# A change to a kernel

A Trainium2 kernel in raw Bass. Each change is traced through the code before it is run; then its result is given, and at the end why.

## The inputs

From the reference program:

~~~python
D_MODEL = 1024
BATCH = 1
SEQ = 512
DEPTH = 1
GDN_HEADS = 4
GDN_HEAD_DIM = 128
GDN_WIDTH = GDN_HEADS * GDN_HEAD_DIM
CONV_WIDTH = 4
CHUNK = 64
SWA_HEADS = 8
SWA_HEAD_DIM = 64
SWA_WIDTH = SWA_HEADS * SWA_HEAD_DIM
DILATED_PATTERNS = ((128, 1), (512, 4), (2048, 16))
NUM_BUCKETS = 32
MAX_DISTANCE = 2048
MIX_WIDTH = GDN_WIDTH + SWA_WIDTH
IN_SIZES = (GDN_WIDTH, GDN_WIDTH, GDN_WIDTH, GDN_WIDTH, GDN_HEADS, GDN_HEADS,
            SWA_WIDTH, SWA_WIDTH, SWA_WIDTH)
IN_COLS = sum(IN_SIZES)
D_FF = ((-(-8 * D_MODEL // 3)) + 255) // 256 * 256
RMS_EPS = 1e-6
DEPTH_2 = 2
GRID_W = 64
CTX_LEN = 256
HEAD_DIM = 64
Q_BLOCK = 128
ROPE_THETA = 10000.0
EPS = 1e-6
MIX_HALF = D_MODEL // 2
NA_HEADS = MIX_HALF // HEAD_DIM
NA_WIN_R = 8
NA_WIN_C = 16
DA_VDIM = 2 * HEAD_DIM
DA_HEADS = MIX_HALF // DA_VDIM
GQA_Q_HEADS = MIX_HALF // HEAD_DIM
GQA_KV_HEADS = GQA_Q_HEADS // 4
HY_WIDTH = MIX_HALF
HY_EMB_DIM = 33
HY_FILTER_ORDER = 64
HY_FAST_DECAY = 0.3
def setup_inputs(seed=0):
    out = dict(first_inputs(seed))
    for name, value in second_inputs(seed + 1).items():
        if name != "x":
            out[name + "_2"] = value
    return out
def setup_inputs(seed=0):
    import zlib
    import numpy as np
    out = dict(_drawn_inputs(seed))
    spreads = {}
    factors = {'ffn_conv_b_2': 7.279,
     'na_q_gain_2': 8.0,
     'na_k_gain_2': 8.0,
     'na_rpb_2': 64.0,
     'da_q_gain_2': 8.0,
     'da_k_gain_2': 8.0,
     'da_lambda_q1_2': 6.789,
     'da_lambda_k1_2': 5.757,
     'da_lambda_q2_2': 8.0,
     'da_lambda_k2_2': 8.0,
     'da_subln_gain_2': 4.798,
     'gqa_q_gain_2': 8.0,
     'gqa_k_gain_2': 8.0,
     'hy_conv_b_2': 4.462,
     'hy_b2_2': 2.732,
     'hy_freq_2': 8.0}
    for name, (base, spread) in spreads.items():
        noise = np.random.default_rng([zlib.crc32(name.encode()), seed]).standard_normal(out[name].shape)
        drawn = base * np.exp(spread * noise) if base else spread * noise
        out[name] = jnp.asarray(drawn.astype(out[name].dtype))
    for name, factor in factors.items():
        out[name] = (out[name] * factor).astype(out[name].dtype)
    return out
~~~

## The kernel

This version passes the check below. Parts that the changes do not touch are left out, as marked.

~~~python
import concourse.bass as bass
import numpy as np
from concourse import mybir
from concourse.alu_op_type import AluOpType as ALU
from contextlib import ExitStack
F32 = mybir.dt.float32
R32 = mybir.dt.float32r
ACT = mybir.ActivationFunctionType
AX = mybir.AxisListType
P = 128
D = 1024
DT = D // P
S = 512
# ... lines 14 to 18 left out
HD = 64
CHUNK = 64
PAIRS = S // P
GH = 4
DECAYS = slice(32, 32 + GH)
GATES = 32 + GH
GRID_W = 64
# ... lines 26 to 57 left out
CONSTS = [("levels", 10 * CHUNK), ("ident", P), ("ones", P), ("ones_d", P), ("heads64", P), ("heads128", P),
          ("later", P), ("upto", P), ("na_mask", GRID_W), ("cos", S), ("sin", S)]
CCOL = {}
_at = 0
for _name, _n in CONSTS:
    CCOL[_name] = (_at, _n)
    _at += _n
NCONST = _at
# ... lines 66 to 76 stand in the diff
    ("w_diff_qk", 8), ("w_diff_v", 4), ("w_na_qk", 8), ("w_na_v", 4), ("w_out_e", 8), ("w_ffn2", FFN_UNITS),
    ("w_gqa", 6), ("w_hy", 12), ("w_out_o", 8), ("w_ffn3", FFN_UNITS),
]
FIRST = {}
UNITS = 0
for _name, _n in STREAM:
    FIRST[_name] = UNITS
    UNITS += _n
ADA = 6 * DT
BEGUN = ["w_dil_qk", "w_ffn1", "w_diff_qk", "w_ffn2", "w_gqa", "w_out_o", "w_ffn3"]
HALVED = {FIRST[name] + SPLITS: n for n, name in enumerate(BEGUN)}
class Serial:
    def __init__(self, eng, own):
        self.eng, self.own, self.n, self.at, self.per = eng, own, 0, None, 0
    def enter(self, at, per):
        self.at, self.per, self.begin = at, per, self.n
# ... lines 93 to 95 left out
        self.at = None
def link(e, ins):
    e.n += 1
    ins.then_inc(e.own, 1)
    e.eng.wait_ge(e.own, e.n if e.at is None else e.at * e.per + (e.n - e.per))
class Core:
    def __init__(self, nc, ctx, dram):
        self.nc, self.ctx, self.dram = nc, ctx, dram
        self.at = nc.sbuf_base + (-nc.sbuf_base) % 32
# ... lines 105 to 130 left out
        self.at = levels_at + (-levels_at) % 32
# ... lines 132 to 138 left out
        self.small = self.place("small", 128)
        self.ps = ctx.enter_context(nc.psum_tensor("ps", [P, 8 * 512], F32))
# ... lines 141 to 155 left out
    def over(self, at, name, cols, dtype=F32):
# ... lines 157 to 161 left out
    def sem(self, name):
        if name not in self.sems:
            self.sems[name] = self.ctx.enter_context(self.nc.semaphore(name))
        return self.sems[name]
    def bank(self, b, n=512, off=0):
        return self.ps[:, b * 512 + off:b * 512 + off + n]
# ... lines 168 to 179 left out
    def after(self, eng, stage):
        eng.wait_ge(self.vector_stages, STAGES.index(stage) + 1)
        eng.wait_ge(self.scalar_stages, STAGES.index(stage) + 1)
    def slot_ready(self, eng, u, loop=None):
        more = 0 if loop is None else loop[0] * (16 * loop[1] // SLOTS)
        eng.wait_ge(self.slot_landed[u % SLOTS], more + 16 * (u // SLOTS + 1))
def stage_end(k, eng, sem, stage):
    eng.sem_inc(sem, 1)
    k.after(eng, stage)
# ... lines 189 to 193 left out
def split_ahead(k, s, upto):
    upto = min(upto, UNITS)
    for u in range(k.u_next, upto):
# ... lines 197 to 199 left out
        rest = slice(HALF if u in HALVED else 0, D)
# ... lines 201 to 277 left out
    before, blocks, n = VALUES[name]
# ... lines 279 to 281 left out
    for at in range(first, blocks, 2):
# ... lines 283 to 288 left out
NORMS = ["norm1", "mix1_post", "norm2", "ffn1_post", "mod_a0", "mod_f0", "mod_a1", "mod_f1"]
LOWERED = ["norm1", "norm2", "mod_a0", "mod_f0", "mod_a1", "mod_f1"]
def norms_before(name):
    return NORMS.index(name)
def keep_warm(k, pe, bank, times):
    for _ in range(times):
        pe.matmul(k.bank(bank), k.const("ident"), k.consts[:, WARM_COL:WARM_COL + 512], start=True, stop=True)
GATHERED = ["norm1", "mix1_post", "ffn1_post", "mod_f0", "mod_a1", "mod_f1"]
# ... lines 297 to 321 left out
        last = pe.matmul(k.bank(6, 1, b), sq[:, buf, b * P:(b + 1) * P], k.const("ones_d")[:, 0:1],
                         start=first and b == 0, stop=end, skip_group_check=True)
    return last
def norm_spread(k, pe, name, n):
    pe.wait_ge(k.sem("norm_inverted"), norms_before(name) + 1)
    for b in range(n // P):
        last = pe.matmul(k.ps[:, 2048 + b * P:2048 + (b + 1) * P], k.small[:, 104 + b:105 + b].broadcast_to([P, P]),
# ... lines 329 to 331 left out
    keep_warm(k, pe, 7, 3)
# ... lines 333 to 363 left out
def norm_rstd(k, v, name, part):
    before = sum(2 if other.startswith("mod_") and other != "mod_f1" else 1 for other in NORMS[:norms_before(name)])
    v.eng.wait_ge(k.sem("norm_spread"), before + part + 1)
    return k.ps[:, 2048:2048 + S] if part == 0 else k.ps[:, 2048 + S:2048 + T]
def modulate_vector(k, v, name, layer, shift0, lo, n):
    c0, bufs, parts = DT * LOWERED.index(name), (k.sq[:, 0, 0:n], k.sq[:, 1, 0:n], k.probs[:, 0, 0:n]), norm_parts(n)
    def lower(t):
        v.eng.wait_ge(k.sem("norm_hi"), c0 + t + 1)
        for q, (a, b) in enumerate(parts):
            ins = v.eng.scalar_tensor_tensor(lo[:, t, a:b], bufs[t % 3][:, a:b], k.mod[:, layer, shift0 + t, q:q + 1],
                                             k.h_hi[:, t, a:b].bitcast(F32), ALU.add, ALU.subtract)
        ins.then_inc(k.sem("norm_lo"), 1)
    for t in range(DT):
        for q, (a, b) in enumerate(parts):
# ... lines 378 to 385 left out
def modulate_scalar(k, s, name, layer, shift0, n, weight):
    c0, bufs = DT * LOWERED.index(name), (k.sq[:, 0, 0:n], k.sq[:, 1, 0:n], k.probs[:, 0, 0:n])
    for t in range(DT):
        s.eng.wait_ge(k.sem("norm_scaled"), c0 + t + 1)
        for q, (a, b) in enumerate(norm_parts(n)):
# ... lines 391 to 396 left out
        for to, at in ((a, a + HD // 2), (a + HD // 2, a)):
# ... lines 398 to 404 left out
class Projection:
# ... lines 406 to 417 left out
    def tensor(self, pe, lo, ready=None):
        k, n = self.k, self.tiles
        for i, events in enumerate(self.slots):
# ... lines 421 to 445 left out
    def scalar(self, s):
        k, n = self.k, self.tiles
        def square(i):
# ... lines 449 to 452 left out
            src = k.ps[:, 1024 * (i % 3):1024 * (i % 3) + size] if i < n else x
# ... lines 454 to 458 left out
        def keep(i):
            x = self.jobs[i][0]
            size = x.shape[-1]
            src = k.ps[:, 1024 * (i % 3):1024 * (i % 3) + size]
# ... lines 463 to 469 left out
        for i, events in enumerate(self.slots):
# ... lines 471 to 477 left out
            for j in events:
# ... lines 479 to 483 left out
                s.eng.activation(k.probs[:, j % 2, 0:size], k.ps[:, 6 * 512:6 * 512 + size], ACT.Sqrt,
                                 bias=k.par(eps), scale=factor).then_inc(self.rooted, 1)
# ... lines 486 to 511 left out
class PairAttention:
    def __init__(self, k, pairs, third, before=None):
# ... lines 514 to 522 left out
        self.wide = [sum(it["keys"].shape[-1] > S for it in pairs[:p]) for p in range(len(pairs) + 1)]
        count, N = dict(self.first), len(pairs)
        self.chunks, self.use, self.freed = {}, {}, []
        for p in range(N + 1):
            if p < N:
                it = pairs[p]
                total, self.chunks[p] = it["blocks"] * (1 if it["joined"] else 2), []
                for c, a in enumerate(range(0, total, 4)):
# ... lines 531 to 538 left out
        self.last = dict(pairs=self.nth(N), parted=self.first["parted"] + self.wide[N], mixed=self.first["mixed"] + joined,
                         scaled=self.first["scaled"] + 2 * N - joined, chunks=count["chunks"], act=count["act"], dve=count["dve"])
    def nth(self, p):
        return self.first["pairs"] + p
    def score_at(self, p, h):
        base = 1536 * (p % 2)
        return base if h == 0 else base + (768 if self.pairs[p]["keys"].shape[-1] > S else 512)
    def probs(self, p, h):
        n = self.pairs[p]["keys"].shape[-1]
        return self.sets[p % 3][:, h * n:(h + 1) * n]
    def probs_turned(self, p, a, b):
        at = 2 * T * (p % 2)
        return self.k.pair_turned[:, at + a * P:at + b * P]
    def small(self, p, first, h):
        at = first + 2 * (p % 2) + h
# ... lines 554 to 559 left out
    def score(self, pe, p):
        k, it = self.k, self.pairs[p]
        n = it["keys"].shape[-1]
# ... lines 563 to 567 left out
        for a in range(0, n, CTX):
# ... lines 569 to 571 left out
            for h in range(2):
                r, at = slice(HD * h, HD * h + HD), self.score_at(p, h)
                last = pe.matmul(k.ps[:, at + a:at + b], it["q"][r], it["keys"][r, a:b], start=True, stop=True)
# ... lines 575 to 579 left out
        for _, use, a, b, _, _ in self.chunks[p][first:end]:
# ... lines 581 to 590 left out
    def sum(self, pe, p):
        k, it, use = self.k, self.pairs[p], self.use[p]
# ... lines 593 to 596 left out
        for b, val in enumerate(it["values"]):
            if it["joined"]:
                last = pe.matmul(k.ps[:, out:out + P], val, self.probs_turned(p, b, b + 1), start=b == 0, stop=b == n - 1)
# ... lines 600 to 641 left out
    def vector(self, v, between=None):
# ... lines 643 to 652 left out
        def largest(p, h):
            it, n, at = self.pairs[p], self.pairs[p]["keys"].shape[-1], self.score_at(p, h)
            if it["bias"] is None:
                v.eng.tensor_reduce(self.small(p, 0, h), k.ps[:, at:at + n], AX.X, ALU.max, negate=True).then_inc(self.maxed, 1)
# ... lines 657 to 704 left out
def plain_norm_vector(k, v, name, gain, lo):
    rstd = norm_rstd(k, v, name, 0)
    c0 = DT * LOWERED.index(name)
    def lower(t):
        v.eng.wait_ge(k.sem("norm_hi"), c0 + t + 1)
        v.eng.tensor_tensor(lo[:, t, 0:S], k.sq[:, t % 2, 0:S], k.h_hi[:, t, 0:S].bitcast(F32),
                            ALU.subtract).then_inc(k.sem("norm_lo"), 1)
# ... lines 712 to 790 left out
        k, at = self.k, ADA * self.ada + n
# ... lines 792 to 809 left out
        k, at = self.k, ADA * self.ada + n
# ... lines 811 to 826 left out
        for scale in (8, 32):
# ... lines 828 to 831 left out
def load_condition(k, eng, place=None):
# ... lines 833 to 868 left out
def ffn_scalar(f, s):
    k, n = f.k, f.n
    for c, (m0, nm) in enumerate(CHUNKS):
# ... lines 872 to 877 left out
        def up(it, static):
            for a in range(2):
# ... lines 880 to 887 left out
                if f.layer is None:
                    s.eng.activation(tmp, k.ps[:, g:g + n], ACT.Silu).then_inc(f.act, 1)
                else:
                    s.eng.activation(tmp, k.ps[:, g:g + n], ACT.Identity, bias=k.params[:, bass.ds(m + f.b, 1)],
                                     scale=k.params[:, bass.ds(m * 3 + (f.w + 1), 1)]).then_inc(f.lin, 1)
# ... lines 893 to 925 left out
def ffn_vector(f, v):
    k, n = f.k, f.n
    for c, (m0, nm) in enumerate(CHUNKS):
        u = f.u0 + f.off(c)
        def up(it, static):
            for a in range(2):
# ... lines 932 to 950 left out
                v.eng.tensor_tensor(tmp[:, 0:n], tmp[:, 0:n], k.ps[:, val:val + n], ALU.mult).then_inc(f.hidden, 1)
                v.eng.wait_ge(f.upper, m + (f.tiles + 1))
                v.eng.tensor_tensor(k.hid_lo[:, it * 2 + a, 0:n], tmp[:, 0:n], k.hid_hi[:, it * 2 + a, 0:n].bitcast(F32),
                                    ALU.subtract).then_inc(f.ready, 1)
# ... lines 955 to 994 left out
def gdn_views(k):
# ... lines 996 to 1007 left out
    b["tt"] = k.view(k.h_flat, 0, 16, CHUNK)
    b["attn"] = k.view(k.h_flat, 2048, 16, CHUNK)
    b["am"] = k.view(k.mix_flat, 0, 16, CHUNK)
    b["state"] = k.view(k.probs_t, 0, GH, P)
# ... lines 1012 to 1018 left out
def pair(q, keys, values, out, bias=None, factor=None):
    return dict(q=q, keys=keys, values=values, blocks=len(values), out=out, bias=bias, factor=factor,
                joined=factor is not None)
def dil_pairs(k):
    q, key, val, bias = dil_views(k)
    out = []
    for t in range(4):
        for i in range(4):
            n = (i + 1) * P
            blk = slice(i * P, n)
            out.append(pair(q[:, t, blk], key[:, t, 0:n], [val[:, b, t * P:(t + 1) * P] for b in range(i + 1)],
                            k.mix[:, 4 + t, blk][:, ::-1], bias=[bias[:, 2 * t + h, S - n:S] for h in range(2)]))
# ... lines 1031 to 1035 left out
def na_pairs(k):
    q, key, val = attn_views(k)
    bias, out = [b.rearrange("p r n -> p (r n)") for b in na_bias(k)], []
    for t in range(4):
        for i in (4, 5, 0, 1, 2, 3):
            vals = [val[:, b, t * P:(t + 1) * P] for b in range(6)]
            blk, at = slice(i * P, (i + 1) * P), (6 - 2 * i) * GRID_W
            if i < 4:
                out.append(pair(q[:, t, blk], key[:, t, 0:T], vals, k.mix[:, t, blk][:, ::-1],
                                bias=[bias[2 * t + h][:, at:at + S] for h in range(2)]))
            else:
                out.append(pair(q[:, t, blk], key[:, t, S:T], vals[4:], k.mix[:, t, blk][:, ::-1],
# ... lines 1048 to 1058 left out
def diff_pairs(k):
    q, key, val = attn_views(k)
    out = []
    for t in range(4):
        vals = [val[:, b, t * P:(t + 1) * P] for b in range(6)]
        for i in range(6):
            blk = slice(i * P, (i + 1) * P)
            out.append(pair(q[:, t, blk], key[:, t, 0:T] if i < 4 else key[:, t, S:T], vals if i < 4 else vals[4:],
                            k.mix[:, 4 + t, blk], factor=k.small[:, 116:117]))
# ... lines 1068 to 1095 left out
def gqa_project_tensor(k, pe):
    v0, evac = FIRST["w_gqa"], k.sem("gqa_evac")
    squares, summed, rooted, normed = k.sem("head_squares"), k.sem("head_summed"), k.sem("head_rooted"), k.sem("head_normed")
    first_units(k, pe, "w_gqa", k.h_hi, k.lo2, (S, CTX), (k.sem("norm_lo"), DT * LOWERED.index("mod_a1")))
    def add(t):
# ... lines 1101 to 1103 left out
        for b in range(PAIRS):
# ... lines 1105 to 1107 left out
    def spread_roots(t):
# ... lines 1109 to 1111 left out
        for b in range(PAIRS):
            for h in range(2):
                at, r = 32 + 8 * (t % 2) + 2 * b + h, slice(HD * h, HD * h + HD)
                last = pe.matmul(k.ps[r, 7 * 512 + b * P:7 * 512 + (b + 1) * P], k.small[:, at:at + 1].broadcast_to([P, HD]),
# ... lines 1116 to 1140 left out
def gqa_project_scalar(k, s):
# ... lines 1142 to 1146 left out
    s.eng.activation(k.sq[:, 0, 0:T], k.ps[:, 0:T], ACT.Square).then_inc(squares, 1)
    swap_halves(s, swapped(k, 0), k.bank(0))
    s.eng.copy(key[:, 0, :], k.ps[:, 0:T]).then_inc(evac, 1)
    split_ahead(k, s, u0 + 2 + SPLITS)
    s.eng.copy(k.probs[:, 1, 0:T], k.ps[:, 1024:1024 + T]).then_inc(evac, 1)
    def root(t):
        s.eng.wait_ge(summed, GQA + 2 + t)
        s.eng.activation(k.small[:, 16 + 8 * (t % 2):24 + 8 * (t % 2)], k.bank(6, 8), ACT.Sqrt, bias=k.par("eps_query"),
                         scale=float(HD)).then_inc(rooted, 1)
    for t in range(4):
# ... lines 1157 to 1162 left out
        if t == 0:
            s.eng.wait_ge(summed, GQA + 1)
            s.eng.activation(k.probs[:, 0, 0:T], k.ps[:, 6 * 512:6 * 512 + T], ACT.Sqrt, bias=k.par("eps"))\
# ... lines 1166 to 1177 left out
def gqa_project_vector(k, v):
# ... lines 1179 to 1194 left out
    def scale(t):
# ... lines 1196 to 1199 left out
    for t in range(1, 4):
        invert(t - 1)
        rotate(t)
        scale(t - 1)
    invert(3)
    scale(3)
# ... lines 1206 to 1233 left out
def spread(ap, n):
    return ap.unsqueeze(2).broadcast_to([ap.shape[0], ap.shape[1], n])
def by_head(k, col):
    return k.small[:, col:col + 16].rearrange("p (b h) -> p h b", h=GH)
def chunk_mat(k, n, blocks):
    return k.const("levels", n * CHUNK, CHUNK).unsqueeze(1).broadcast_to([P, blocks, CHUNK])
HALVES = (slice(0, CHUNK), slice(CHUNK, P))
def small_bank(k, b, rows=slice(0, P)):
    return k.ps[rows, b * 512:b * 512 + PAIRS * CHUNK].rearrange("p (b n) -> p b n", b=PAIRS)
def start_vector(k, v):
# ... lines 1244 to 1249 left out
    link(v, v.eng.scalar_tensor_tensor(k.small[:, 116:117], k.small[:, 115:116], -LAM_INIT, k.small[:, 114:115],
                                      ALU.add, ALU.subtract))
# ... lines 1252 to 1261 left out
def dil_project_tensor(k, pe):
# ... lines 1263 to 1266 left out
    for off, n, b in ((0, 512, 6), (512, LINE - 512, 7)):
        pe.matmul(k.ps[0:8, b * 512:b * 512 + n], rel, hot[:, off:off + n], start=True, stop=False)
        last = pe.matmul(k.ps[0:8, b * 512:b * 512 + n], k.consts[0:1, CCOL["ones"][0]:CCOL["ones"][0] + 8],
# ... lines 1270 to 1273 left out
def dil_project_vector(k, v):
# ... lines 1275 to 1278 left out
    v.eng.tensor_scalar(k.big[0:8, 11528:11528 + LINE], k.ps[0:8, 6 * 512:6 * 512 + LINE], -1.0, None, ALU.mult)\
# ... lines 1280 to 1284 left out
def dil_project_scalar(k, s):
    q, key, _, _ = dil_views(k)
    evac = k.sem("dil_project_evac")
    for j in range(8):
# ... lines 1289 to 1291 left out
        if j < 4:
            s.eng.activation(q[:, j, :].rearrange("p (b n) -> p b n", b=4)[:, :, ::-1], src.rearrange("p (b n) -> p b n", b=4),
                             ACT.Copy, scale=-HD ** -0.5).then_inc(evac, 1)
# ... lines 1295 to 1305 left out
def gdn_project_tensor(k, pe):
    slot = FIRST["w_gdn_gates"] % SPLITS
    pe.wait_ge(k.lo_done, FIRST["w_gdn_gates"] + 1)
    for b in range(DT):
        w = slice(b * GATES, (b + 1) * GATES)
        last = products(pe, k.ps[0:GATES, 512:2 * 512], (k.w_hi[:, slot, w], k.w_lo[:, slot, w]),
# ... lines 1312 to 1322 left out
def gdn_project_scalar(k, s):
# ... lines 1324 to 1333 left out
    def root(j):
# ... lines 1335 to 1337 left out
        s.eng.activation(k.probs[:, j % 2, 0:S], k.bank(5 + 2 * (j % 2)), ACT.Sqrt, bias=k.par("eps_delta" if j < 4 else "eps"),
                         scale=float(P) if j < 4 else 1.0).then_inc(k.sem("head_rooted"), 1)
    for j in range(16):
# ... lines 1341 to 1344 left out
        if j < 12:
            s.eng.activation(x[:, j, :], src, ACT.Copy, scale=k.par("conv_w", 4 * j + 3)).then_inc(k.sem("gdn_lin"), 1)
# ... lines 1347 to 1375 left out
def gdn_gates_scalar(k, s, j):
    beta, _, soft = gate_rows(k)
    if j == 0:
        s.eng.activation(beta, k.ps[0:GH, 512:512 + S], ACT.Exp, scale=-1.0).then_inc(k.sem("gates_exp"), 1)
        link(s, s.eng.activation(k.small[DECAYS, 120:121], k.par("a_log")[DECAYS], ACT.Exp))
        s.eng.wait_ge(k.sem("gates_exp"), 1)
    if j == 1:
        s.eng.wait_ge(k.sem("gates_abs"), 1)
        link(s, s.eng.activation(soft, soft, ACT.Exp, scale=-1.0))
        s.eng.activation(soft, soft, ACT.Ln, bias=k.par("one")[DECAYS]).then_inc(k.sem("gates_exp"), 1)
# ... lines 1386 to 1391 left out
def gdn_gates_vector(k, v, j):
    beta, y, soft = gate_rows(k)
    if j == 0:
        link(v, v.eng.tensor_scalar(y, k.ps[DECAYS, 512:512 + S], k.par("dt_bias")[DECAYS], None, ALU.add))
# ... lines 1396 to 1412 left out
def gdn_gates_tensor(k, pe, j):
    beta, y, _ = gate_rows(k)
    if j == 3:
        pe.wait_ge(k.sem("gates_rows"), 1)
        for row, at, bank in ((y, DECAYS, 1), (beta, slice(0, GH), 3)):
            for b in range(PAIRS):
# ... lines 1419 to 1425 left out
def gdn_masks_tensor(k, pe):
    m = gdn_views(k)
    for h in range(GH):
        for bank, tile, left in ((0, 8 + h, "masks_v_left"), (1, 4 + h, "masks_k_left")):
            if h >= 1:
                pe.wait_ge(k.sem(left), h)
            for b in range(PAIRS):
# ... lines 1433 to 1437 left out
        for b in range(PAIRS):
# ... lines 1439 to 1441 left out
        for b in range(PAIRS):
            for r in HALVES:
                upto, decay = k.const("upto")[r, r], m["tt"][r, 4 * h + b, :]
                pe.matmul(small_bank(k, base, r)[:, b, :], upto, decay, start=True, stop=True)
                last = pe.matmul(small_bank(k, base + 1, r)[:, b, :], decay, upto, start=True, stop=True)
        last.then_inc(k.sem("masks_sums"), 1)
def gdn_masks_vector(k, v):
    m = gdn_views(k)
    g_col = by_head(k, 16)
    def masked(h):
        blk = slice(4 * h, 4 * h + 4)
        v.eng.wait_ge(k.sem("masks_exp"), 3 * h + 3)
        link(v, v.eng.tensor_tensor(m["a"][:, blk, :], m["a"][:, blk, :], chunk_mat(k, LATER, 4), ALU.mult))
        link(v, v.eng.tensor_tensor(m["at"][:, blk, :], m["at"][:, blk, :], chunk_mat(k, UPTO, 4), ALU.mult))
    for h in range(GH):
        blk = slice(4 * h, 4 * h + 4)
        v.eng.tensor_tensor(m["tt"][:, blk, :], chunk_mat(k, LATER, 4), spread(g_col[:, h, :], CHUNK), ALU.mult)\
            .then_inc(k.sem("masks_decays"), 1)
        v.eng.wait_ge(k.sem("masks_turned"), 2 * h + 1)
        v.eng.tensor_tensor(m["v_tok"][:, blk, :], k.bank(0).rearrange("p (b n) -> p b n", b=PAIRS),
                            spread(by_head(k, 32)[:, h, :], P), ALU.mult).then_inc(k.sem("masks_v_left"), 1)
# ... lines 1463 to 1466 left out
def gdn_masks_scalar(k, s):
    m = gdn_views(k)
    for h in range(GH):
        blk = slice(4 * h, 4 * h + 4)
        s.eng.wait_ge(k.sem("masks_turned"), 2 * h + 2)
        s.eng.copy(m["k_tok"][:, blk, :], k.bank(1).rearrange("p (b n) -> p b n", b=4)).then_inc(k.sem("masks_k_left"), 1)
        s.eng.wait_ge(k.sem("masks_sums"), h + 1)
        base = 2 + 3 * (h % 2)
        for dst, src in ((m["a"][:, blk, :], small_bank(k, base)), (m["at"][:, blk, :], small_bank(k, base + 1)),
# ... lines 1476 to 1478 left out
def gdn_products_tensor(k, pe):
    m = gdn_views(k)
    x = m["qkvg"]
    for h in range(GH):
        for b in range(PAIRS):
            for e, r in enumerate(HALVES):
                at = slice(b * P + e * CHUNK, b * P + (e + 1) * CHUNK)
                kb = x[:, 4 + h, at]
                pe.matmul(small_bank(k, h, r)[:, b, :], kb, kb, start=True, stop=True)
                last = pe.matmul(small_bank(k, 4 + h, r)[:, b, :], kb, x[:, h, at], start=True, stop=True)
        last.then_inc(k.sem("products_made"), 1)
    for h in range(GH):
        pe.wait_ge(k.sem("products_used"), h + 1)
        for b in range(PAIRS):
            for r in HALVES:
                last = pe.matmul(small_bank(k, h, r)[:, b, :], m["a"][r, 4 * h + b, :], k.const("ident")[r, r], start=True, stop=True)
        last.then_inc(k.sem("products_turned"), 1)
def gdn_products_vector(k, v):
    m = gdn_views(k)
    for h in range(GH):
        blk = slice(4 * h, 4 * h + 4)
        link(v, v.eng.tensor_tensor(m["a"][:, blk, :], m["a"][:, blk, :], spread(by_head(k, 32)[:, h, :], CHUNK), ALU.mult))
        v.eng.wait_ge(k.sem("products_made"), h + 1)
        v.eng.tensor_tensor(m["a"][:, blk, :], small_bank(k, h), m["a"][:, blk, :], ALU.mult).then_inc(k.sem("products_used"), 1)
        v.eng.wait_ge(k.sem("products_used"), h + 1)
    first_level(k, v, m["t"], m["a"], LEVELS)
def first_level(k, v, dst, src, level):
    link(v, v.eng.tensor_tensor(dst, src, chunk_mat(k, level, 16), ALU.mult))
    link(v, v.eng.tensor_tensor(dst, chunk_mat(k, IDENT, 16), dst, ALU.subtract))
def gdn_products_scalar(k, s):
    m = gdn_views(k)
    for h in range(GH):
        s.eng.wait_ge(k.sem("products_turned"), h + 1)
        link(s, s.eng.copy(m["a_turned"][:, 4 * h:4 * h + 4, :], small_bank(k, h)))
LEVELS = 6
LATER, UPTO, IDENT = 7, 8, 9
def gdn_invert_vector(k, v):
    m = gdn_views(k)
    def mask(lev):
        v.eng.tensor_tensor(m["am"], m["a_turned"], chunk_mat(k, lev + 1, 16), ALU.mult).then_inc(k.sem("inv_masked"), 1)
        v.eng.wait_ge(k.sem("inv_masked"), lev + 1)
    mask(0)
    for h in range(GH):
        blk = slice(4 * h, 4 * h + 4)
        link(v, v.eng.tensor_tensor(m["attn"][:, blk, :], small_bank(k, 4 + h), m["at"][:, blk, :], ALU.mult))
    first_level(k, v, m["tt"], m["a_turned"], 0)
    v.eng.sem_inc(k.sem("inv_begun"), 1)
    for lev in range(LEVELS - 1):
        if lev < LEVELS - 2:
            v.eng.wait_ge(k.sem("inv_x"), GH * lev + GH)
            mask(lev + 1)
# ... lines 1530 to 1536 stand in the diff
    m = gdn_views(k)
    keep_warm(k, pe, 0, 1)
    for lev in range(LEVELS - 1):
        pe.wait_ge(k.sem("inv_masked"), lev + 1)
        for h in range(GH):
            if lev >= 1:
                pe.wait_ge(k.sem("inv_updated"), GH * (lev - 1) + h + 1)
            for b in range(PAIRS):
                for r in HALVES:
                    last = pe.matmul(small_bank(k, h, r)[:, b, :], m["am"][r, 4 * h + b, :], m["t"][r, 4 * h + b, :],
                                     start=True, stop=True)
            last.then_inc(k.sem("inv_x"), 1)
        for h in range(GH):
            pe.wait_ge(k.sem("inv_x_kept"), GH * lev + h + 1)
            if lev == 0 and h == 0:
                pe.wait_ge(k.sem("inv_begun"), 1)
# ... lines 1553 to 1603 stand in the diff
        r, c = slice(CHUNK * (n % 2), CHUNK * (n % 2) + CHUNK), slice(CHUNK * n, CHUNK * (n + 1))
        out = lambda h: k.ps[:, h * 512 + n * CHUNK:h * 512 + (n + 1) * CHUNK]
        for h in range(GH):
            if n:
                pe.wait_ge(k.sem("scan_state"), GH * (n - 1) + h + 1)
            pe.matmul(k.ps[r, (4 + h) * 512:(4 + h) * 512 + P], m["wt"][:, 4 * h + n // 2, r],
                      m["state"][:, h, :], start=True, stop=True).then_inc(k.sem("scan_read"), 1)
        for h in range(GH):
            pe.matmul(out(h), m["state"][:, h, :], m["qkvg"][:, h, c], start=True, stop=False)
        for h in range(GH):
            pe.wait_ge(k.sem("scan_new"), GH * n + h + 1)
            pe.matmul(k.bank(4 + h, P, P), m["k_tok"][r, 4 * h + n // 2, :], m["v_new"][r, h, :],
# ... lines 1616 to 1619 left out
def gdn_scan_vector(k, v):
    m = gdn_views(k)
    for n in range(S // CHUNK):
        r = slice(CHUNK * (n % 2), CHUNK * (n % 2) + CHUNK)
        for h in range(GH):
            v.eng.wait_ge(k.sem("scan_read"), GH * n + h + 1)
            v.eng.tensor_tensor(m["v_new"][r, h, :], m["u"][r, 4 * h + n // 2, :], k.ps[r, (4 + h) * 512:(4 + h) * 512 + P],
                                ALU.subtract).then_inc(k.sem("scan_new"), 1)
        for h in range(GH):
            v.eng.wait_ge(k.sem("scan_added"), GH * n + h + 1)
            v.eng.scalar_tensor_tensor(m["state"][:, h, :], m["state"][:, h, :],
                                       m["egc"][:, h, CHUNK * n + CHUNK - 1:CHUNK * (n + 1)], k.bank(4 + h, P, P),
                                       ALU.mult, ALU.add).then_inc(k.sem("scan_state"), 1)
    v.eng.wait_ge(k.sem("scan_state"), GH * (S // CHUNK))
# ... lines 1634 to 1641 left out
def gdn_out_tensor(k, pe):
    for h in range(GH):
        pe.wait_ge(k.sem("gdn_out_squares"), h + 1)
        for b in range(PAIRS):
            last = pe.matmul(k.bank(4, 1, PAIRS * h + b), k.sq[:, h % 2, b * P:(b + 1) * P], k.const("heads128")[:, 0:1],
# ... lines 1647 to 1649 left out
    for h in range(GH):
        if h >= 2:
            pe.wait_ge(k.sem("gdn_out_normed"), h - 1)
        for b in range(PAIRS):
            at = 32 + PAIRS * h + b
# ... lines 1655 to 1669 left out
def mix1_out_vector(k, v):
    m = k.view(k.big, 0, DT, S)
    for j in range(DT):
        if j >= 2:
            norm_gather(k, v, "mix1_post", j - 1, S)
# ... lines 1675 to 1677 left out
    norm_invert(k, v, "mix1_post", S)
def hy_project_scalar(k, s):
    x = hy_views(k)["x"]
    for j in range(12):
# ... lines 1682 to 1685 left out
        s.eng.activation(x[:, j, :], k.bank(2 * (j % 4)), ACT.Identity, bias=k.par("hy_conv_b", j),
                         scale=k.par("hy_conv_w", 3 * j + 1)).then_inc(k.sem("hy_lin"), 1)
# ... lines 1688 to 1704 left out
def hy_project_tensor(k, pe, j):
    b = hy_views(k)
    if j == 0:
        pe.wait_ge(k.sem("hy_net_loaded"), 64)
        pe.matmul(k.ps[0:ORDER, 512:512 + S], b["w1"], b["feats"], start=True, stop=True).then_inc(k.sem("hy_layer"), 1)
    for n, w in ((1, "w2"), (2, "w3")):
        if j == 2 * n:
            pe.wait_ge(k.sem("hy_sin"), n)
            pe.matmul(k.ps[0:ORDER, 512:512 + S], b[w], k.probs[0:ORDER, 0, 0:S], start=True, stop=True)\
                .then_inc(k.sem("hy_layer"), 1)
    if 6 <= j < 10:
# ... lines 1716 to 1719 left out
        if t >= 2:
            pe.wait_ge(k.sem("hy_taps_made"), t - 1)
        hid = k.probs[0:ORDER, 0, 0:S].rearrange("p (n two) -> p two n", two=2)[:, t // 2, (t % 2) * P:(t % 2 + 1) * P]
        for half, bank in enumerate((3, 5) if t % 2 == 0 else (7, 1)):
# ... lines 1724 to 1728 left out
def hy_net_vector(k, v, n):
    r = slice(0, ORDER)
    arg, turns = k.probs[r, 1, 0:S], k.sq[r, 0, 0:S]
    v.eng.wait_ge(k.sem("hy_layer"), n + 1)
    link(v, v.eng.tensor_scalar(arg, k.ps[r, 512:512 + S], k.par("hy_b", n)[r], k.par("hy_freq")[r], ALU.add, ALU.mult))
    link(v, v.eng.tensor_scalar(turns, arg, 1.0 / (2.0 * np.pi), ROUND, ALU.mult, ALU.add))
    link(v, v.eng.tensor_scalar(turns, turns, ROUND, None, ALU.subtract))
# ... lines 1736 to 1738 left out
def hy_taps_vector(k, v, t):
# ... lines 1740 to 1748 left out
    ins.then_inc(k.sem("hy_taps_made"), 1)
    v.eng.wait_ge(k.sem("hy_taps_made"), t + 1)
    v.eng.tensor_tensor(b["even"][:, t, :], fwd, bwd, ALU.add)
    v.eng.tensor_tensor(b["odd"][:, t, :], fwd, bwd, ALU.subtract).then_inc(k.sem("hy_folded"), 1)
# ... lines 1753 to 1762 left out
def hy_transform_tensor(k, pe, f, cos_src, sin_src, bank):
    tables, col = hy_views(k)["tables"], slice(f * P, (f + 1) * P)
# ... lines 1765 to 1780 left out
        last = pe.matmul(k.bank(0, 1, c), k.sq[:, 1, c * P:(c + 1) * P], k.const("ones")[:, 0:1], start=True, stop=True)
# ... lines 1782 to 1815 left out
def hy_inverse_scalar(k, s):
    b = hy_views(k)
    s.eng.wait_ge(k.unit_done, FIRST["w_hy"] + 12)
    mix_split_scalar(k, s, "mix_o", S, range(DT // 2))
    def skipped(c):
        s.eng.wait_ge(k.sem("hy_z_made"), c + 1)
        s.eng.activation(k.mix[:, 4 + c, 0:S], b["x"][:, 8 + c, :], ACT.Identity, bias=k.par("zero"), scale=k.par("hy_skip", c))\
            .then_inc(k.sem("hy_skipped"), 1)
# ... lines 1824 to 1832 stand in the diff
    s.eng.wait_ge(k.sem("hy_z_made"), 4)
    for c in range(4):
# ... lines 1835 to 1841 stand in the diff
    s.eng.wait_ge(k.sem("hy_kernel_bins"), 2)
    s.eng.wait_ge(k.sem("hy_spectrum"), 1)
    left(1, odd_banks, "hy_kernel_left")
    s.eng.wait_ge(k.sem("hy_bins"), 2)
    s.eng.wait_ge(k.sem("hy_kernel_kept"), 2)
    left(1, even_banks, "hy_bins_left")
    split_half(k, s, "w_out_o")
# ... lines 1849 to 1851 left out
def hy_mirror_vector(k, v, c, si, bank, done):
    v.eng.tensor_tensor(c[:, 0, :], k.sq[:, 0, 0:S], k.bank(bank(1)), ALU.add)
    v.eng.tensor_tensor(c[:, 1, :], k.sq[:, 0, 0:S], k.bank(bank(1)), ALU.subtract)
    v.eng.tensor_tensor(si[:, 0, :], k.sq[:, 1, 0:S], k.bank(bank(3)), ALU.add)
    v.eng.tensor_tensor(si[:, 1, :], k.bank(bank(3)), k.sq[:, 1, 0:S], ALU.subtract).then_inc(done, 1)
def hy_inverse_vector(k, v):
# ... lines 1858 to 1871 left out
    def spectrum(f):
# ... lines 1873 to 1875 left out
        link(v, v.eng.tensor_tensor(yc, yc, part, ALU.subtract))
# ... lines 1877 to 1879 left out
    def unfolded(f, a, e):
        uw = b["uw"][f]
        v.eng.tensor_tensor(uw[:, 0, a:e], yc[:, 0, a:e], yc[:, 1, a:e], ALU.add)
        v.eng.tensor_tensor(uw[:, 1, a:e], yc[:, 0, a:e], yc[:, 1, a:e], ALU.subtract)
        v.eng.tensor_tensor(uw[:, 2, a:e], ys[:, 0, a:e], ys[:, 1, a:e], ALU.subtract)
# ... lines 1885 to 1908 left out
def sync_program(k, sp):
    d = k.dram
    for half, landed in enumerate(k.x_loaded):
        tiles = slice(half * DT // 2, (half + 1) * DT // 2)
# ... lines 1913 to 1917 left out
    for name, n in STREAM:
# ... lines 1919 to 1928 left out
        for a in range(looped * SLOTS, n):
            if name == "w_out_e" and a == SLOTS + SPLITS:
                k.after(sp, "na_project")
                for t in (1, 2, 3):
                    load_na_bias(k, sp, t)
            if name == "w_na_qk" and a == SLOTS + SPLITS:
                k.after(sp, "diff_attend")
                load_na_bias(k, sp, 0)
            if name == "w_hy" and a == SLOTS + SPLITS:
                k.after(sp, "gqa_project")
# ... lines 1939 to 1954 left out
    k.after(sp, "ffn3")
    sp.dma_start(d["out"], k.x[:, :, 0:S]).then_inc(k.sem("out_written"), 16)
    sp.wait_ge(k.sem("out_written"), 16)
def gpsimd_program(k, pool):
    def lower(a, it=0):
        pool.wait_ge(k.hi_done, it * SLOTS + (a + 1))
        pool.tensor_tensor(k.w_lo[:, a % SPLITS, :], k.ring[:, a % SLOTS, :], k.w_hi[:, a % SPLITS, :].bitcast(F32),
                           ALU.subtract).then_inc(k.lo_done, 1)
    def lower_halves(u):
        a, b = slice(0, HALF), slice(HALF, D)
        pool.wait_ge(k.half_hi, HALVED[u] + 1)
        pool.tensor_tensor(k.w_lo[:, u % SPLITS, a], k.ring[:, u % SLOTS, a], k.w_hi[:, u % SPLITS, a].bitcast(F32),
                           ALU.subtract).then_inc(k.half_lo, 1)
        pool.wait_ge(k.hi_done, u + 1)
        pool.tensor_tensor(k.w_lo[:, u % SPLITS, b], k.ring[:, u % SLOTS, b], k.w_hi[:, u % SPLITS, b].bitcast(F32),
                           ALU.subtract).then_inc(k.lo_done, 1)
# ... lines 1971 to 2011 left out
def tensor_program(k, pe):
    start_tensor(k, pe)
    k.after(pe, "start")
    norm_gathered_sum(k, pe, "norm1", S)
    dil_project_tensor(k, pe)
    k.after(pe, "dil_project")
    k.pairs["dil"].tensor(pe)
    k.after(pe, "dil_attend")
    pe.wait_ge(k.loaded_late, 48)
    gdn_project_tensor(k, pe)
    k.after(pe, "gdn_project")
    gdn_masks_tensor(k, pe)
    k.after(pe, "gdn_masks")
# ... lines 2025 to 2031 stand in the diff
    k.after(pe, "gdn_scan")
    gdn_out_tensor(k, pe)
    mix_lower = lambda name: (k.sem("mix_lower"), DT * MIXES.index(name))
    k.after(pe, "gdn_out")
    dense_tensor(k, pe, "w_out1", DT, k.h_hi, k.mix_lo, (S,), k.sem("mix1_evac"), mix_lower("mix1"), nbuf=3)
    norm_gathered_sum(k, pe, "mix1_post", S)
    norm_tensor(k, pe, "norm2", S)
    norm_lo = lambda name: (k.sem("norm_lo"), DT * LOWERED.index(name))
    ffn_tensor(ffn1(k), pe, norm_lo("norm2"))
    norm_tensor(k, pe, "mod_a0", T)
    diff_project(k).tensor(pe, k.lo2, norm_lo("mod_a0"))
    k.after(pe, "diff_project")
    k.pairs["diff"].tensor(pe)
    k.after(pe, "diff_attend")
    na_project(k).tensor(pe, k.lo2)
    k.after(pe, "na_project")
    k.pairs["na"].tensor(pe)
    k.after(pe, "na_attend")
    dense_tensor(k, pe, "w_out_e", DT, k.h_hi, k.mix_lo, (S, CTX), k.sem("mix_e_evac"), mix_lower("mix_e"), nbuf=3)
    norm_gathered_sum(k, pe, "mod_f0", T)
    ffn_tensor(Ffn(k, "w_ffn2", 0, T, 1, "mod_a1"), pe, norm_lo("mod_f0"))
    gqa_project_tensor(k, pe)
    k.after(pe, "gqa_project")
    k.pairs["gqa"].tensor(pe)
    k.after(pe, "gqa_attend")
# ... lines 2057 to 2059 left out
    norm_gathered_sum(k, pe, "mod_f1", S)
    ffn_tensor(Ffn(k, "w_ffn3", 1, S, None, None), pe, norm_lo("mod_f1"))
def scalar_program(k, act):
    s = Serial(act, k.sem("scalar_own"))
    end = lambda stage: stage_end(k, act, k.scalar_stages, stage)
# ... lines 2065 to 2078 left out
    k.pairs["dil"].scalar(s)
    end("dil_attend")
    act.wait_ge(k.loaded_late, 48)
    gdn_project_scalar(k, s)
    end("gdn_project")
    gdn_masks_scalar(k, s)
    end("gdn_masks")
# ... lines 2086 to 2092 stand in the diff
    gdn_out_scalar(k, s)
    end("gdn_out")
    mix_split_scalar(k, s, "mix1", S)
    end("mix1_split")
    along_scalar(k, s, "w_out1", k.sem("mix1_evac"), "mix1_post", m1, S)
    end("mix1_out")
    updated_scalar(k, s, "norm2", 0, S)
    end("mix1_post")
    plain_norm_scalar(k, s, "norm2", "w_ffn1")
    end("norm2")
# ... lines 2103 to 2121 left out
    modulate_scalar(k, s, "mod_f0", 0, 24, T, "w_ffn2")
    end("mod_f0")
    ffn_scalar(Ffn(k, "w_ffn2", 0, T, 1, "mod_a1"), s)
    end("ffn2")
    modulate_scalar(k, s, "mod_a1", 1, 0, T, "w_gqa")
    end("mod_a1")
    gqa_project_scalar(k, s)
    end("gqa_project")
# ... lines 2130 to 2136 stand in the diff
    end("mix_o_out")
    modulate_scalar(k, s, "mod_f1", 1, 24, S, "w_ffn3")
    end("mod_f1")
    ffn_scalar(Ffn(k, "w_ffn3", 1, S, None, None), s)
    end("ffn3")
def vector_program(k, dve):
    v = Serial(dve, k.sem("vector_own"))
    end = lambda stage: stage_end(k, dve, k.vector_stages, stage)
# ... lines 2145 to 2156 left out
    dve.wait_ge(k.sem("dil_bias"), 16)
    k.pairs["dil"].vector(v)
    end("dil_attend")
    dve.wait_ge(k.loaded_late, 48)
    gdn_project_vector(k, v)
    end("gdn_project")
    gdn_masks_vector(k, v)
    end("gdn_masks")
# ... lines 2165 to 2171 stand in the diff
    end("gdn_scan")
    gdn_out_vector(k, v)
    end("gdn_out")
    mix_split_vector(k, v, "mix1", S)
    end("mix1_split")
    mix1_out_vector(k, v)
    end("mix1_out")
    post_norm_vector(k, v, "mix1_post", m1, "g_mix_post", "norm2", S)
    end("mix1_post")
    plain_norm_vector(k, v, "norm2", "g_ffn_pre", k.lo3)
    end("norm2")
# ... lines 2183 to 2201 left out
    modulate_vector(k, v, "mod_f0", 0, 24, k.lo3, T)
    end("mod_f0")
    ffn_vector(Ffn(k, "w_ffn2", 0, T, 1, "mod_a1"), v)
    end("ffn2")
    modulate_vector(k, v, "mod_a1", 1, 0, k.lo2, T)
    end("mod_a1")
    gqa_project_vector(k, v)
    end("gqa_project")
# ... lines 2210 to 2216 stand in the diff
    end("mix_o_out")
    modulate_vector(k, v, "mod_f1", 1, 24, k.lo3, S)
    end("mod_f1")
    ffn_vector(Ffn(k, "w_ffn3", 1, S, None, None), v)
    end("ffn3")
def build(nc, dram):
    with ExitStack() as ctx:
        k = Core(nc, ctx, dram)
# ... lines 2225 to 2241 left out
def constants():
# ... lines 2243 to 2245 left out
    same = i // CHUNK == j // CHUNK
# ... lines 2247 to 2253 left out
    r, c = i % CHUNK, np.arange(CHUNK)[None, :]
    for lev in range(LEVELS):
        s = 1 << lev
        out["levels"][:, lev * CHUNK:(lev + 1) * CHUNK] = (r // (2 * s) == c // (2 * s)) & (r // s + 1 == c // s)
    for n, mat in ((LEVELS, r == c + 1), (LATER, r > c), (UPTO, r <= c), (IDENT, r == c)):
        out["levels"][:, n * CHUNK:(n + 1) * CHUNK] = mat & ((c % 2 == 0) if n == LEVELS else True)
# ... lines 2260 to 2361 left out
    both = lambda v: np.repeat(cols(v), 2, axis=1)
# ... lines 2363 to 2407 left out
~~~

## The check

Each version is built for the chip and then run in the instruction-level simulator with its race detector on. The run must end, and the outputs must be finite and agree with the reference within bounds. A version can fail by a data race, a semaphore race, a deadlock, NaN or inf, wrong values, a read of memory that it has not written, or a refusal by the build. The simulator fills memory that was never written with NaN and refuses most reads of bytes that still belong to an earlier tile.

## Change 1, to the kernel above

~~~diff
--- before.py
+++ after.py
@@ -66,11 +66,11 @@
 WARM_COL = CCOL["ident"][0]
 STAGES = [
     "start", "norm1", "dil_project", "dil_attend", "gdn_project", "gdn_masks",
-    "gdn_products", "gdn_invert", "gdn_apply", "gdn_scan", "gdn_out", "mix1_split", "mix1_out", "mix1_post", "norm2",
+    "gdn_products", "gdn_apply", "gdn_scan", "gdn_out", "mix1_split", "mix1_out", "mix1_post", "norm2",
     "ffn1", "ffn1_post",
     "mod_a0", "diff_project", "diff_attend", "na_project", "na_attend",
     "mix_e_split", "mix_e_out", "mod_f0", "ffn2",
-    "mod_a1", "gqa_project", "gqa_attend", "hy_project", "hy_inverse", "mix_o_out", "mod_f1", "ffn3", "end",
+    "mod_a1", "gqa_project", "gqa_attend", "hy_inverse", "mix_o_out", "mod_f1", "ffn3", "end",
 ]
 STREAM = [
     ("w_dil_qk", 8), ("w_dil_v", 4), ("w_gdn_gates", 1), ("w_gdn", 16), ("w_out1", 8), ("w_ffn1", FFN_UNITS),
@@ -1530,7 +1530,8 @@
         for h in range(GH):
             blk = slice(4 * h, 4 * h + 4)
             v.eng.wait_ge(k.sem("inv_z"), GH * lev + h + 1)
-            link(v, v.eng.tensor_tensor(m["t"][:, blk, :], m["t"][:, blk, :], small_bank(k, 4 + h), ALU.subtract))
+            if lev < LEVELS - 2:
+                link(v, v.eng.tensor_tensor(m["t"][:, blk, :], m["t"][:, blk, :], small_bank(k, 4 + h), ALU.subtract))
             v.eng.tensor_tensor(m["tt"][:, blk, :], m["tt"][:, blk, :], small_bank(k, h), ALU.subtract).then_inc(k.sem("inv_updated"), 1)
             v.eng.wait_ge(k.sem("inv_updated"), GH * lev + h + 1)
 def gdn_invert_tensor(k, pe):
@@ -1553,51 +1554,66 @@
             for b in range(PAIRS):
                 i = 4 * h + b
                 for r in HALVES:
-                    pe.matmul(small_bank(k, 4 + h, r)[:, b, :], m["tt"][r, i, :], m["a"][r, i, :], start=True, stop=True)
+                    if lev < LEVELS - 2:
+                        pe.matmul(small_bank(k, 4 + h, r)[:, b, :], m["tt"][r, i, :], m["a"][r, i, :], start=True, stop=True)
                     last = pe.matmul(small_bank(k, h, r)[:, b, :], m["a"][r, i, :], m["tt"][r, i, :], start=True, stop=True)
             last.then_inc(k.sem("inv_z"), 1)
 def gdn_invert_scalar(k, s):
     m = gdn_views(k)
+    def keys(h):
+        for b in range(PAIRS):
+            i, at = 4 * h + b, GH * b + h
+            s.eng.activation(m["kbe"][:, i, :], m["k_tok"][:, i, :], ACT.Copy, scale=k.small[:, 80 + at:81 + at])\
+                .then_inc(k.sem("apply_kbe"), 1)
+        s.eng.wait_ge(k.sem("apply_kbe"), PAIRS * (h + 1))
+        for b in range(PAIRS):
+            i, at = 4 * h + b, GH * b + h
+            s.eng.activation(m["k_tok"][:, i, :], m["k_tok"][:, i, :], ACT.Copy, scale=k.small[:, 64 + at:65 + at])\
+                .then_inc(k.sem("apply_keys"), 1)
     for lev in range(LEVELS - 1):
         for h in range(GH):
             s.eng.wait_ge(k.sem("inv_x"), GH * lev + h + 1)
             s.eng.copy(m["a"][:, 4 * h:4 * h + 4, :], small_bank(k, h)).then_inc(k.sem("inv_x_kept"), 1)
             s.eng.wait_ge(k.sem("inv_x_kept"), GH * lev + h + 1)
+        if lev < GH:
+            keys(lev)
 def gdn_apply_vector(k, v):
     m = gdn_views(k)
     for h in range(GH):
-        blk = slice(4 * h, 4 * h + 4)
-        v.eng.tensor_tensor(m["kbe"][:, blk, :], m["k_tok"][:, blk, :], spread(by_head(k, 80)[:, h, :], P), ALU.mult).then_inc(k.sem("apply_kbe"), 1)
-        v.eng.wait_ge(k.sem("apply_kbe"), h + 1)
-        link(v, v.eng.tensor_tensor(m["k_tok"][:, blk, :], m["k_tok"][:, blk, :], spread(by_head(k, 64)[:, h, :], P), ALU.mult))
         link(v, v.eng.tensor_tensor(m["qkvg"][:, h, :], m["qkvg"][:, h, :], m["egc"][:, h, :], ALU.mult))
+    link(v, v.eng.memset(m["state"], 0.0))
     for n in range(2):
-        v.eng.wait_ge(k.sem("apply_made"), 2 * n + 2)
+        v.eng.wait_ge(k.sem("apply_turned"), n + 1)
         for e, r in enumerate(HALVES):
             link(v, v.eng.tensor_copy(m["wt"][:, 8 * n:8 * n + 8, r], k.bank(4 + 2 * n + e).rearrange("p (b n) -> p b n", b=8)))
-    link(v, v.eng.memset(m["state"], 0.0))
 def gdn_apply_scalar(k, s):
     m = gdn_views(k)
     for h in range(GH):
         s.eng.wait_ge(k.sem("apply_made"), h + 1)
         s.eng.copy(m["u"][:, 4 * h:4 * h + 4, :], k.bank(h).rearrange("p (b n) -> p b n", b=4)).then_inc(k.sem("apply_kept"), 1)
     s.eng.wait_ge(k.sem("apply_kept"), GH)
+    s.eng.wait_ge(k.sem("apply_keys"), GH * PAIRS)
 def gdn_apply_tensor(k, pe):
     m = gdn_views(k)
-    for h in range(GH):
-        pe.wait_ge(k.sem("apply_kbe"), h + 1)
-        for b in range(PAIRS):
-            i = 4 * h + b
-            for e, r in enumerate(HALVES):
-                pe.matmul(k.ps[r, h * 512 + b * P:h * 512 + (b + 1) * P], m["tt"][r, i, :], m["v_tok"][r, i, :], start=True, stop=True)
-        for b in range(PAIRS):
-            i = 4 * h + b
-            for e, r in enumerate(HALVES):
-                last = pe.matmul(k.bank(4 + 2 * (h // 2) + e, CHUNK, (i % 8) * CHUNK), m["kbe"][r, i, :], m["tt"][r, i, :],
-                                 start=True, stop=True)
-        last.then_inc(k.sem("apply_made"), 1)
+    for n in range(2):
+        for h in (2 * n, 2 * n + 1):
+            pe.wait_ge(k.sem("inv_updated"), GH * (LEVELS - 2) + h + 1)
+            for b in range(PAIRS):
+                i = 4 * h + b
+                for e, r in enumerate(HALVES):
+                    last = pe.matmul(k.ps[r, h * 512 + b * P:h * 512 + (b + 1) * P], m["tt"][r, i, :], m["v_tok"][r, i, :],
+                                     start=True, stop=True)
+            last.then_inc(k.sem("apply_made"), 1)
+        for h in (2 * n, 2 * n + 1):
+            pe.wait_ge(k.sem("apply_kbe"), PAIRS * (h + 1))
+            for b in range(PAIRS):
+                i = 4 * h + b
+                for e, r in enumerate(HALVES):
+                    last = pe.matmul(k.bank(4 + 2 * n + e, CHUNK, (i % 8) * CHUNK), m["kbe"][r, i, :], m["tt"][r, i, :],
+                                     start=True, stop=True)
+        last.then_inc(k.sem("apply_turned"), 1)
     pe.wait_ge(k.sem("apply_kept"), 1)
-    keep_warm(k, pe, 0, 4)
+    keep_warm(k, pe, 0, 1)
 def gdn_scan_tensor(k, pe):
     m = gdn_views(k)
     for n in range(S // CHUNK):
@@ -1824,9 +1840,6 @@
     def left(f, bank, done):
         link(s, s.eng.copy(k.sq[:, 0, 0:S], k.bank(bank(0))))
         s.eng.copy(k.sq[:, 1, 0:S], k.bank(bank(2))).then_inc(k.sem(done), 1)
-    s.eng.wait_ge(k.sem("hy_taps_made"), 4)
-    for c in range(3):
-        skipped(c)
     s.eng.wait_ge(k.sem("hy_kernel_bins"), 1)
     s.eng.wait_ge(k.sem("hy_summed"), 1)
     left(0, odd_banks, "hy_kernel_left")
@@ -1835,7 +1848,9 @@
         s.eng.wait_ge(k.sem("hy_z_turned"), c + 1)
         s.eng.copy(b["z"][:, :, c * P:(c + 1) * P], k.bank(turned_bank(c)).rearrange("p (t n) -> p t n", t=4))\
             .then_inc(k.sem("hy_z_kept"), 1)
-    skipped(3)
+    s.eng.wait_ge(k.sem("hy_taps_made"), 4)
+    for c in range(4):
+        skipped(c)
     s.eng.wait_ge(k.sem("hy_bins"), 1)
     s.eng.wait_ge(k.sem("hy_kernel_kept"), 1)
     left(0, even_banks, "hy_bins_left")
@@ -2025,7 +2040,6 @@
     gdn_products_tensor(k, pe)
     k.after(pe, "gdn_products")
     gdn_invert_tensor(k, pe)
-    k.after(pe, "gdn_invert")
     gdn_apply_tensor(k, pe)
     k.after(pe, "gdn_apply")
     gdn_scan_tensor(k, pe)
@@ -2086,7 +2100,6 @@
     gdn_products_scalar(k, s)
     end("gdn_products")
     gdn_invert_scalar(k, s)
-    end("gdn_invert")
     gdn_apply_scalar(k, s)
     end("gdn_apply")
     end("gdn_scan")
@@ -2130,7 +2143,6 @@
     k.pairs["gqa"].scalar(s)
     end("gqa_attend")
     hy_project_scalar(k, s)
-    end("hy_project")
     hy_inverse_scalar(k, s)
     end("hy_inverse")
     along_scalar(k, s, "w_out_o", k.sem("mix_o_evac"), "mod_f1", k.x, S)
@@ -2165,7 +2177,6 @@
     gdn_products_vector(k, v)
     end("gdn_products")
     gdn_invert_vector(k, v)
-    end("gdn_invert")
     gdn_apply_vector(k, v)
     end("gdn_apply")
     gdn_scan_vector(k, v)
@@ -2210,7 +2221,6 @@
     k.pairs["gqa"].vector(v)
     end("gqa_attend")
     hy_project_vector(k, v)
-    end("hy_project")
     hy_inverse_vector(k, v)
     end("hy_inverse")
     residual_vector(k, v, "w_out_o", 1, S, k.sem("mix_o_evac"), "mod_f1")
~~~

### Trace

1. The diff in order.
 - STAGES loses `gdn_invert` and `hy_project`; later indices shift.
 - `gdn_invert_vector`: at lev 4 the `t` update from bank 4+h goes.
 - `gdn_invert_tensor`: at lev 4 the matmul into bank 4+h goes.
 - `gdn_invert_scalar`: gains `keys(h)` (`kbe`, `k_tok`, small columns 64..95, `apply_kbe`, `apply_keys`).
 - `gdn_apply_vector`: loses the key products, moves the memset of `state` up, waits on `apply_turned`.
 - `gdn_apply_scalar`: gains a wait on `apply_keys`.
 - `gdn_apply_tensor`: regrouped in two halves; waits on `inv_updated` and `apply_kbe`; one warming matmul.
 - `hy_inverse_scalar`: all four `skipped` now stand after the z copies.
 - The programs drop `end("gdn_invert")`, `k.after(pe, "gdn_invert")` and `end("hy_project")`.

2. Stage numbering. `after` waits for `STAGES.index(stage) + 1`, and both vector and scalar drop the same two increments. gdn_products is 7, gdn_apply becomes 8, on both semaphores. The diff drops two ends on each engine and two names. The counts agree.

3. Last level, lev = 4. Is `t` needed afterwards? It is read by `m["am"]...m["t"]` at the start of a level, and no lev 5 exists. `gdn_apply_tensor` reads `tt`, `v_tok`, `kbe`. At lev 4 `last` is still the bank h matmul, so `inv_z` reaches 4*4+4 = 20, and vector waits for 17..20. `inv_updated` also reaches 20. The arithmetic result in `tt` does not depend on the dropped `t`. Closed.

4. Scalar levels with the keys. At lev 0 scalar copies four x banks, `inv_x_kept` = 4, then runs `keys(0)`; at lev 3 `keys(3)`; lev 4 has none. Column for head h, block b: `80 + GH*b + h`. The old operand was `by_head(k, 80)`, whose rearrange "(b h) -> h b" gives 80 + 4b + h. For h=2, b=3 both give 94. The keys use 64 + 4b + h likewise. ACT.Copy with a [P, 1] scale is the form used with `k.par("conv_w", 4 * j + 3)`, and the Trainium skill's ScalarE page gives scale as an immediate or a per-partition pointer, so the operand is legal.

5. In-place hazard on `k_tok`. Four activations read it and raise `apply_kbe` to 4(h+1); `s.eng.wait_ge(k.sem("apply_kbe"), PAIRS * (h + 1))` stands before the in-place scaling. For h=0 the wait is 4, for h=3 it is 16. Only ScalarE increments that semaphore, and its queue is strict FIFO. The first write of `k_tok`, in `gdn_masks_scalar`, lies before the gdn_masks stage. No printed products or inversion line reads `k_tok`. The scan reads it after gdn_apply, whose scalar end follows `wait_ge(apply_keys, 16)`, and 4 heads * 4 = 16 increments. Closed.

6. Does writing `kbe` earlier hit a live view? The write now overlaps inversion, where `a_turned` is read by `mask` up to lev 3, `at` by the four `attn` products, and `a`, `t`, `tt`, `am` by PE. The placements printed are `tt` h_flat 0..1023, `attn` h_flat 2048..3071, `am` mix_flat 0..1023, `state` probs_t 0..511. The line that places `kbe` is left out, so nothing printed shows an overlap or excludes one. It stays a residual risk.

7. PE without the invert barrier, `tt`. For h=0 PE waits `inv_updated >= 17`, which is the increment on the lev 4 `tt` update of head 0; h=3 waits for 20. The increment sits on the writing instruction, so `tt` has landed. Heads 1..3 may still be updated, in other blocks. Bank h: vector reads it for z in that same update, so apply's write to bank h comes after the read. For h=0, vector can be reading bank 1 while PE writes bank 0; different banks.

8. Banks 4..7. Vector last reads bank 4+h at lev 3, through `link`, before `inv_updated` passes 12+h+1. The first kbe matmul into banks 4 and 5 comes after `inv_updated` 18. The `attn` reads of banks 4..7 precede `inv_begun`. Nothing else touches these banks at lev 4. Within apply, e=0 goes to bank 4+2n and e=1 to 5+2n, so the two row tiles write different banks. For the v_tok products the two row tiles share bank h but write partitions 0..63 and 64..127, which are different quadrants. Slots `(i % 8) * CHUNK`: i=0..7 for n=0, 8..15 for n=1, eight times 64 = 512 columns, one bank. No overlap.

9. Readers of the apply banks. Scalar waits `apply_made >= h+1`, now attached to the last v_tok matmul; PE completes matmuls in program order by the TensorE page of the Trainium skill, so all eight have landed. Later kbe matmuls never touch banks 0..3. Vector waits `apply_turned` 1, then 2, each raised by the last kbe matmul of the pair: `last` after the second h loop. It reads banks 4,5 then 6,7; PE for n=1 writes 6,7 while vector reads 4,5. The final `keep_warm` writes bank 0 after `apply_kept >= 1`, which is the copy of bank 0. Fine.

10. Does `u` written earlier hurt? `apply_made` for head h now precedes the kbe matmuls, so `u` would race if it lay over `kbe`; over `v_tok` it would be safe, since head h's v_tok has been read. Over `a`, `t` or `am` it would also be safe: PE's lev 4 reads complete before `apply_made`, and vector's last mask precedes. The placement of `u` is left out.

11. `state` memset. It now runs beside the apply matmuls rather than after them. No printed invert or apply operand is `state`; other tenants of `probs_t` 0..511 are not printed. The `link` waits it out before the stage ends, and the scan reads it after `k.after(pe, "gdn_apply")`. The q times egc product changes qkvg heads 0..3, whose printed earlier reader is `gdn_products_tensor`; scalar reaches end("gdn_products") only after `products_turned` 4, which follows those matmuls. Closed.

12. Deadlock around the inversion. Scalar at lev 1 is delayed by `keys(0)`, but the keys wait only on `apply_kbe`, which scalar feeds. PE waits on vector (`inv_updated`), scalar (`apply_kbe`, 16 before lev 4) and `apply_kept` 1, which needs only `apply_made` 1. Vector needs `apply_turned`. Chain is acyclic.

13. Hyena reorder. `skipped(c)` writes `k.mix[:, 4 + c, 0:S]` and reads x[8+c]. Vector still reads `fwd` and `bwd` after `hy_taps_made` 4 (the "even" and "odd" lines), so without the hy_project barrier that count alone would not cover any taps scratch in mix. The new place is behind `hy_kernel_bins >= 1`, and a bins result made from the folded taps implies the fold. The PE line that makes it wait on `hy_folded` is left out, but it needs `even` and `odd` as data.

14. Can the reorder hang? `left(0, odd_banks, ...)` waits `hy_kernel_bins` 1 and `hy_summed` 1; these would have to depend on `hy_skipped` to form a cycle. Previously skipped(3) already stood after both and after the z copies, so full skip completion was never a precondition of them; whether a partial count (1..3) was one lies in left-out lines. `hy_z_made` 4 is waited before the z copies, so `skipped` meets no new wait.

15. The hy_project barrier. Scalar's opening of `hy_inverse` waits `unit_done` for w_hy+12 before splitting into shared buffers, so the projection matmuls are done with their operand. `left` writes sq only after bins and sums; `hy_net_vector`'s use of sq as `turns` feeds the hidden layer that those taps come from. Vector's unseen opening lines of `hy_inverse_vector` cannot be checked.

16. Weighing. Every printed handover closes with a count on the producing instruction or behind a wait for it. The riskiest new access is the `kbe` write during inversion: its consumer is closed by `pe.wait_ge(k.sem("apply_kbe"), PAIRS * (h + 1))`, while its storage stands in left-out lines. For `tt` the closing line is `pe.wait_ge(k.sem("inv_updated"), GH * (LEVELS - 2) + h + 1)`. The forecast is a pass; if it fails, a data race over an aliased view is likeliest.

Verdict before the run: it passes the check (chance of passing: 77 in 100).

### Result

The version passed the check. It also gave the right result on a Trainium2 chip.

## Why change 1 passed

A near version failed with a data race:

~~~text
PsumBankConflict: PSUM bank conflict (core 0): PE WRITE(ps) and the earlier DVE READ(ps) both use PSUM bank 4, partitions 0-31, and nothing orders them: the earlier instruction is DVE instruction #317 and engine PE is only synchronized with DVE instructions through #311.
Prior Instruction I-17179 : DVE TensorCopy wait:S[apply_turned]>=1 out=[dt.float32@big_54_set+14336:[[16384, 128], [128, 8], [1, 64]]] in=[dt.float32@ps_set+2048:[[4096, 128], [1, 512]]]  update:S[vector_own]++1
[cut]
~~~

From that version to this one:

~~~diff
--- before.py
+++ after.py
@@ -1613,5 +1613,6 @@
                                      start=True, stop=True)
         last.then_inc(k.sem("apply_turned"), 1)
-    keep_warm(k, pe, 4, 1)
+    pe.wait_ge(k.sem("apply_kept"), 1)
+    keep_warm(k, pe, 0, 1)
 def gdn_scan_tensor(k, pe):
     m = gdn_views(k)
~~~

The easiest place to break is the last PE instruction of `gdn_apply_tensor`. `last.then_inc(k.sem("apply_turned"), 1)` releases VectorE to copy `wt` out of banks 4 to 7 while PE runs on into its warming matmul, and no PE wait covers those copies before `k.after(pe, "gdn_apply")`. The warming write must therefore stay out of those banks.

The near version wrote `keep_warm(k, pe, 4, 1)`. Its message names the pair: a PE write against DVE #317, a TensorCopy waiting for `apply_turned`>=1 and reading `ps_set+2048`, which is 4 × 512, the start of bank 4. PE was synchronized with DVE only through #311.

This version has `pe.wait_ge(k.sem("apply_kept"), 1)` and `keep_warm(k, pe, 0, 1)`. The first `apply_kept` increment sits on the ScalarE copy of bank 0, so that read is finished. VectorE's last read of bank 0 is the level 4 `tt` update, covered by the PE wait for `inv_updated` 17. The passing kernel before the change had the same `apply_kept` wait and bank 0. The rule comes from the message and from the Trainium skill's PSUM page: two engines on one bank and quadrant must be ordered.

The trace in hindsight. The forecast was right. Step 9 decided it: the warming write goes to bank 0 "after `apply_kept >= 1`, which is the copy of bank 0"; steps 7 and 8 close the other bank handovers.

Step 5 is false in "No printed products or inversion line reads `k_tok`": `keys`, inside `gdn_invert_scalar`, reads it in 32 activations, 16 into `kbe` and 16 in place. Its `apply_kbe` wait still orders them.

Steps 6, 10, 11, 13, 14 and 15 leaned on left-out placements or Hyena lines. The simulator pass settles that none raced or hung there; the chip run showed a right result. Step 16 ranked the unseen `kbe` storage as riskiest, while the near run shows the warming bank as a real edge.

To carry over. When a warming matmul follows a semaphore that releases another engine to read PSUM, check that its bank's last reader on every engine is already waited for by PE, and that the bank is not among those just released.
